# A change to a kernel

A Trainium2 kernel in Tile. Each change is traced through the code before it is run; then its result is given, and at the end why.

## The inputs

From the reference program:

~~~python
D_MODEL = 1024
BATCH = 1
SEQ = 1024
DEPTH = 1
GLA_HEADS = 4
GLA_DK = 64
GLA_DV = 128
GLA_RANK = 16
GLA_TAU = 16.0
GLA_CHUNK = 64
SGU_GROUPS = 4
SGU_DC = 128
SGU_CHUNK = 128
D_FF = 4 * D_MODEL
EPS = 1e-6
GLA_QK = GLA_HEADS * GLA_DK
GLA_V = GLA_HEADS * GLA_DV
SGU_W = SGU_GROUPS * SGU_DC
D_MIX = GLA_V + SGU_W
IN_SIZES = (GLA_QK, GLA_QK, GLA_V, GLA_V, GLA_RANK, GLA_RANK, SGU_W, SGU_W)
D_IN = GLA_QK * 2 + GLA_V * 2 + GLA_RANK * 2 + SGU_W * 2
SPLIT_POINTS = (GLA_QK, 2 * GLA_QK, 2 * GLA_QK + GLA_V, 2 * GLA_QK + 2 * GLA_V,
                2 * GLA_QK + 2 * GLA_V + GLA_RANK, 2 * GLA_QK + 2 * GLA_V + 2 * GLA_RANK,
                2 * GLA_QK + 2 * GLA_V + 2 * GLA_RANK + SGU_W)
_first_inputs = first_inputs
_narrow_inputs = first_inputs
D_MIX_2 = 2 * D_MODEL
D_SSM = D_MIX_2 // 2
SSM_HEAD_DIM = 64
SSM_HEADS = D_SSM // SSM_HEAD_DIM
SSM_GROUPS = 2
SSM_HEADS_PER_GROUP = SSM_HEADS // SSM_GROUPS
D_STATE = 128
D_CONV = 5
CHUNK = 128
def setup_inputs(seed=0):
    out = dict(first_inputs(seed))
    for name, value in second_inputs(seed + 1).items():
        if name != "x":
            out[name + "_2"] = value
    for name, value in third_inputs(seed + 2).items():
        if name != "x":
            out[name + "_3"] = value
    return out
def setup_inputs(seed=0):
    import zlib
    import numpy as np
    out = dict(_drawn_inputs(seed))
    spreads = {}
    factors = {}
    for name, (base, spread) in spreads.items():
        noise = np.random.default_rng([zlib.crc32(name.encode()), seed]).standard_normal(out[name].shape)
        drawn = base * np.exp(spread * noise) if base else spread * noise
        out[name] = __import__('jax').numpy.asarray(drawn.astype(out[name].dtype))
    for name, factor in factors.items():
        out[name] = (out[name] * factor).astype(out[name].dtype)
    return out
~~~

## The kernel

This version passes the check below. Parts that the changes do not touch are left out, as marked.

~~~python
import math
from contextlib import ExitStack
import numpy as np
import concourse.bass as bass
import concourse.tile as tile
from concourse import mybir
from concourse._compat import with_exitstack
from concourse.masks import make_identity
F32 = mybir.dt.float32
F32R = mybir.dt.float32r
BF16 = mybir.dt.bfloat16
U8 = mybir.dt.uint8
I32 = mybir.dt.int32
AF = mybir.ActivationFunctionType
OP = mybir.AluOpType
AX = mybir.AxisListType
PSUM = bass.MemoryType.PSUM
DRAM = bass.MemoryType.DRAM
S = 1024
NT = 8
ROW_BUFS = 34
LOW = 2000
A = 3
MAN = ('PE', 'DVE', 'Activation', 'Pool')
PCOLS = {}
# ... lines 26 to 34 left out
NPCOL = _n
class Kern:
    def __init__(self, ctx, tc, a):
# ... lines 38 to 41 left out
        self.cst = e(tc.tile_pool(name="cst", bufs=1))
        self.big = e(tc.tile_pool(name="big", bufs=2))
        self.rows = e(tc.tile_pool(name="rows", bufs=ROW_BUFS))
        self.sm = e(tc.tile_pool(name="sm", bufs=2))
        self.ps = e(tc.tile_pool(name="ps", bufs=2, space=PSUM))
        self.dr = e(tc.tile_pool(name="dr", bufs=1, space=DRAM))
        c = self.cst
        self.pv = c.tile([128, NPCOL], F32, name="pv")
        self.ident = c.tile([128, 128], F32, name="ident")
        make_identity(nc, self.ident)
    def consts(self):
        self.nc.sync.dma_start(self.pv, self.a["params"])
    def row(self, dt=F32, name="r", shape=(128, 1024)):
        return self.rows.tile(list(shape), dt, name=name, tag="row")
    def mm(self, shape=(128, 1024)):
        return self.ps.tile(list(shape), F32, name="mm", tag="mm")
    def tp(self, shape=(128, 4, 128)):
        return self.ps.tile(list(shape), F32, name="tp", tag="tp")
    def ax(self, shape=(128, 4, 128)):
        return self.ps.tile(list(shape), F32, name="ax", tag="ax")
    def small(self, shape, name, dt=F32, bufs=2):
        return self.sm.tile(list(shape), dt, name=name, tag=name, bufs=bufs)
    def p(self, name, i=0, n=1):
        o, w = PCOLS[name]
        return self.pv[:, o + i:o + i + n]
    def dram(self, name, shape, dt=F32):
        return self.dr.tile(list(shape), dt, name=name, tag=name)
    def bcast_row(self, name, n, off=0, dst=None):
        src = self.a[name]
        if dst is None:
            dst = self.row(name="bc_" + name)[:, :n]
        self.nc.sync.dma_start(dst, bass.AP(tensor=src.tensor, offset=src.offset + off, ap=[[0, 128], [1, n]]))
        return dst
    def weights(self, src, shape):
        nc = self.nc
        low = nc.gpsimd if self.pool_low else nc.vector
        raw = self.big.tile([128, 2048], F32, name="wraw", tag="wraw")
        nc.sync.dma_start(raw, src)
        hi = self.big.tile([128, 2048], F32R, name="whi", tag="whi")
        lo = self.big.tile([128, 2048], F32R, name="wlo", tag="wlo")
        for s in (slice(0, 1024), slice(1024, 2048)):
            nc.scalar.copy(hi[:, s], raw[:, s])
            low.tensor_sub(lo[:, s], raw[:, s], hi[:, s].bitcast(F32))
        v = lambda t: t.rearrange("p (k c) -> p k c", k=shape[0])
        return v(hi), v(lo)
    def mm3(self, out, lhs, rhs, first=True, last=True):
        t = self.nc.tensor
        t.matmul(out, lhs[0], rhs[0], start=first, stop=False)
        t.matmul(out, lhs[0], rhs[1], start=False, stop=False)
        t.matmul(out, lhs[1], rhs[0], start=False, stop=last)
    def proj_t(self, w, j, hT, m=128):
        out = self.mm((m, 1024))
        nk = len(hT)
        for h in range(2):
            for k in range(nk):
                s = slice(h * 512, h * 512 + 512)
                c = slice(j * m, j * m + m)
                self.mm3(out[:, s], (w[0][:, k, c], w[1][:, k, c]), (hT[k][0][:, s], hT[k][1][:, s]),
                         k == 0, k == nk - 1)
        return out
    def proj_t2(self, w, hT, mid=None):
        out = [self.mm(), self.mm()]
        for h in range(2):
            if h and mid:
                mid()
            s = slice(h * 512, h * 512 + 512)
            for j in range(2):
                c = slice(j * 128, j * 128 + 128)
                for k in range(8):
                    self.mm3(out[j][:, s], (w[0][:, k, c], w[1][:, k, c]), (hT[k][0][:, s], hT[k][1][:, s]), k == 0, k == 7)
        return out
    def proj_n(self, w, hT, toks, n, out=None):
        if out is None:
            out = self.mm((128, len(toks), n))
        nk = len(hT)
        for i, t in enumerate(toks):
            s = slice(t * 128, t * 128 + 128)
            for k in range(nk):
                self.mm3(out[:, i], (hT[k][0][:, s], hT[k][1][:, s]), (w[0][:, k], w[1][:, k]),
                         k == 0, k == nk - 1)
        return out
    def split(self, src, name="h", pool=False):
        hi, lo = self.row(F32R, name + "h"), self.row(F32R, name + "l")
        self.nc.scalar.copy(hi, src)
        (self.nc.gpsimd if pool else self.nc.vector).tensor_sub(lo, src, hi.bitcast(F32))
        return hi, lo
    def rsqrt(self, ssq, shape, scale, eps, name="rs"):
# ... lines 129 to 143 left out
    def rms_rows(self, X, t0, eps, out=None, n=2):
        rs = self.rms_stats(X, t0, eps, n)
        for i in range(n):
            self.nc.vector.tensor_scalar((out or X)[t0 + i], X[t0 + i], rs[:, i:i + 1], None, op0=OP.mult)
    def rms_stats(self, X, t0, eps, n=2):
        ssq = self.small([128, n], f"ssq{n}r", bufs=4)
        for i in range(n):
            self.nc.scalar.activation(self.sm.tile([128, 1024], BF16, name="junk", tag="cb"), X[t0 + i], AF.Square, accum_out=ssq[:, i:i + 1])
        return self.rsqrt(ssq, [128, n], 1.0 / 1024, eps, f"rs{n}r")
    def ln_stats(self, X, t0, eps, sums):
        m = self.small([128, 2], "lnm", bufs=4)
        self.nc.vector.tensor_scalar(m, sums, -1.0 / 1024, None, op0=OP.mult)
        ssq = self.small([128, 2], "ssq2r", bufs=4)
        for i in range(2):
            self.nc.scalar.activation(self.sm.tile([128, 1024], BF16, name="junk", tag="cb"), X[t0 + i], AF.Square, bias=m[:, i:i + 1], accum_out=ssq[:, i:i + 1])
        return m, self.rsqrt(ssq, [128, 2], 1.0 / 1024, eps, "rs2r")
    def new_hT(self):
        return [(self.row(F32R, "hTh"), self.row(F32R, "hTl")) for _ in range(8)]
    def turn(self, hT, half, xn, g, b=None):
        nc = self.nc
        xn = xn[half * 4:half * 4 + 4]
        for k in range(8):
            p = self.tp()
            for i in range(4):
                nc.tensor.transpose(p[:, i], xn[i][:, k * 128:k * 128 + 128], self.ident)
            s = slice(half * 512, half * 512 + 512)
            hi, lo = hT[k][0][:, s], hT[k][1][:, s]
            pf = p.rearrange("p a b -> p (a b)")
            gc = self.p(g, k)
            if b is None:
                nc.scalar.activation(hi, pf, AF.Copy, scale=gc)
                nc.vector.scalar_tensor_tensor(lo, pf, gc, hi.bitcast(F32), op0=OP.mult, op1=OP.subtract)
            else:
                f = self.row(name="lnf", shape=(128, 512))
                nc.scalar.activation(f, pf, AF.Identity, bias=self.p(b, k), scale=gc)
                nc.scalar.copy(hi, f)
                nc.vector.tensor_sub(lo, f, hi.bitcast(F32))
    def load_rows(self, src, ts=range(8)):
        X = []
        for t in ts:
            r = self.row(name="X")
            self.nc.sync.dma_start(r, src[t * 128:t * 128 + 128])
            X.append(r)
        return X
    def out_add(self, X, mixT, wname, g0, banks=False):
        for c in range(2):
            w = self.weights(self.a[wname][g0, c], (4, 512))
            for t0 in range(0, 8, 2):
                if banks:
                    for t in (t0, t0 + 1):
                        p = (self.ax if t % 2 else self.tp)((128, 1, 512))
                        self.proj_n(w, mixT, (t,), 512, p)
                        x = X[t][:, c * 512:c * 512 + 512]
                        self.nc.vector.tensor_add(x, p[:, 0], x)
                    continue
                p = self.proj_n(w, mixT, (t0, t0 + 1), 512)
                for i in range(2):
                    x = X[t0 + i][:, c * 512:c * 512 + 512]
                    self.nc.vector.tensor_add(x, p[:, i], x)
    def out_last(self, X, mixT, wname, done, pre, sums=None):
        w = [self.weights(self.a[wname + "_l"][i], (2, 1024)) for i in range(2)]
        for ts, ks in ((range(4), range(4)), (range(4, 8), range(2)), (range(4, 8), range(2, 4))):
            for t in ts:
                p = self.mm()
                for c in range(2):
                    s = slice(c * 512, c * 512 + 512)
                    for k in ks:
                        m = mixT[k]
                        tc = slice(t * 128, t * 128 + 128)
                        self.mm3(p[:, s], (m[0][:, tc], m[1][:, tc]), (w[k // 2][0][:, k % 2, s], w[k // 2][1][:, k % 2, s]),
                                 k == ks[0], k == ks[-1])
                if ks[-1] == 3 and sums is not None:
                    self.nc.vector.scalar_tensor_tensor(X[t], p, 0.0, X[t], op0=OP.add, op1=OP.add, accum_out=sums[:, t:t + 1])
                else:
                    self.nc.vector.tensor_add(X[t], p, X[t])
                if ks[-1] == 3:
                    done(t)
            if ks[-1] == 1:
                self.first = pre()
    def mix_load(self, d, k0):
        out = []
        for k in range(4):
            r = self.row(name="mixr")
            self.nc.sync.dma_start(r, d[k0 + k])
            out.append(r)
        return out
    def mix_rows(self, d, k0):
        return [self.split(r, "mx") for r in self.mix_load(d, k0)]
    def gate2(self, p, out):
        t = self.row(name="gt")
        self.nc.scalar.activation(t, p, AF.Tanh, scale=0.5)
        self.nc.vector.scalar_tensor_tensor(out, t, 1.0, p, op0=OP.add, op1=OP.mult)
def block(f):
    def g(K, X):
        with K.tc.tile_pool(name=f.__name__, bufs=1) as K.blk:
            return f(K, X)
    return g
@block
def block1(K, X):
    nc, a = K.nc, K.a
    hT = K.new_hT()
    mixd = K.dram("mixd1", [8, 128, 1024])
    gated = K.dram("gated1", [4, 128, 1024])
    kd, qd = K.dram("kd1", [4, 64, 1024]), K.dram("qd1", [4, 64, 1024])
    vd = K.dram("vd1", [4, 128, 8, 128])
    X, wv = [], []
# ... lines 250 to 264 left out
    waf = K.blk.tile([128, 8, 32], F32, name="waf")
    nc.sync.dma_start(waf, a["w_a1"])
    wah, wal = (K.blk.tile([128, 8, 32], F32R, name=n) for n in ("wah", "wal"))
# ... lines 268 to 270 left out
    aT = K.blk.tile([32, 1024], F32, name="aT")
    nc.scalar.copy(aT, p)
    w2 = K.blk.tile([32, 4, 128], F32, name="w2a")
# ... lines 274 to 276 left out
    scm = K.blk.tile([128, 1024], BF16, name="scm")
# ... lines 278 to 282 left out
    nc.gpsimd.iota(jp, pattern=[[1, 128]], base=0, channel_multiplier=-1, allow_small_or_imprecise_dtypes=True)
    mk = K.blk.tile([128, 2, 128], U8, name="mk1")
# ... lines 285 to 290 left out
    for dst, gi, sc in ((kd, 6, 1.0), (qd, 7, 0.125)):
        w = K.weights(a["w_in1"][gi], (8, 256))
        for j in range(2):
            p = K.proj_t(w, j, hT)
            r = K.row(name="kq")
            nc.scalar.activation(r, p, AF.Copy, scale=sc)
            nc.sync.dma_start(dst[2 * j:2 * j + 2].rearrange("h d t -> (h d) t"), r)
    v3 = lambda t: t.rearrange("p (n c) -> p n c", c=64)
    def decays(h):
        e, m = K.row(name="le"), K.row(name="lm")
        for s in range(2):
            sl = slice(s * 512, s * 512 + 512)
            p = K.ax((128, 512))
            nc.tensor.matmul(p, w2[:, h], aT[:, sl], start=True, stop=True)
            nc.scalar.activation(e[:, sl], p, AF.Abs, bias=K.p("ba", h))
            nc.vector.tensor_scalar(m[:, sl], p, K.p("ba", h), 0.0, op0=OP.add, op1=OP.min)
        nc.scalar.activation(e, e, AF.Exp, scale=-1.0)
        nc.scalar.activation(e, e, AF.Ln, bias=1.0)
        nc.vector.tensor_sub(m, m, e)
        c = K.row(name="cum")
        nc.vector.tensor_tensor_scan(c[0:64], scm[0:64], m[0:64], 0.0, op0=OP.mult, op1=OP.add)
        nc.vector.tensor_tensor_scan(c[64:128, ::-1], scm[64:128, ::-1], m[64:128, ::-1], 0.0, op0=OP.mult, op1=OP.add)
        return c
    def gla(h, c):
        kk, qq, V = K.row(name="kk"), K.row(name="qq"), K.row(name="V", shape=(128, 8, 128))
        for u in range(2):
            nc.sync.dma_start(kk[64 * u:64 * u + 64], kd[h])
            nc.sync.dma_start(qq[64 * u:64 * u + 64], qd[h])
        nc.sync.dma_start(V, vd[h])
        c3 = v3(c)
        cm, cl, dec = (K.small([128, 16], n) for n in ("cm", "cl", "dec"))
        nc.vector.tensor_copy(cm[0:64], c3[0:64, :, 32])
        nc.vector.tensor_copy(cm[64:128], c3[64:128, :, 31])
        nc.vector.tensor_copy(cl[0:64], c3[0:64, :, 63])
        nc.vector.tensor_copy(cl[64:128], c3[64:128, :, 0])
        nc.scalar.activation(dec, cl, AF.Exp, scale=1.0 / 16)
        qi, ki, kl = (K.row(name=n) for n in ("qi", "ki", "kl"))
        nc.vector.tensor_tensor(v3(kl), c3, cl[:, :, None].to_broadcast([128, 16, 64]), op=OP.subtract)
        nc.scalar.activation(kl, kl, AF.Exp, scale=-1.0 / 16)
        nc.vector.tensor_mul(kl, kl, kk)
        nc.vector.tensor_tensor(v3(qi), c3, cm[:, :, None].to_broadcast([128, 16, 64]), op=OP.subtract)
        nc.scalar.activation(ki, qi, AF.Exp, scale=-1.0 / 16)
        nc.vector.tensor_mul(ki, ki, kk)
        nc.scalar.activation(qi, qi, AF.Exp, scale=1.0 / 16)
        nc.vector.tensor_mul(qi, qi, qq)
        nc.scalar.activation(c, c, AF.Exp, scale=1.0 / 16)
        nc.gpsimd.tensor_mul(c, c, qq)
        qb = c
        kn = K.row(name="kn", shape=(128, 8, 128))
        for half in range(2):
            p = K.tp()
            for i in range(4):
                t = half * 4 + i
                nc.tensor.transpose(p[:, i], kl[:, t * 128:t * 128 + 128], K.ident)
            nc.scalar.copy(kn[:, half * 4:half * 4 + 4], p)
        kv = [K.row(name="kv", shape=(128, 8, 128)) for _ in range(2)]
        for q in range(2):
            for u in range(2):
                p = K.ax()
                pr = slice(64 * u, 64 * u + 64)
                for i in range(4):
                    t = q * 4 + i
                    nc.tensor.matmul(p[:, i], kn[pr, t], V[pr, t], start=True, stop=True)
                nc.scalar.copy(kv[q][:, u::2], p)
        AT = K.row(name="AT", shape=(128, 8, 128))
        nc.gpsimd.memset(AT, 0.0)
        for half in range(2):
            for dr in range(2):
                p = K.ax()
                for i in range(4):
                    s = slice((half * 4 + i) * 128, (half * 4 + i) * 128 + 128)
                    pr = slice(64 * dr, 64 * dr + 64)
                    nc.tensor.matmul(p[:, i], ki[pr, s], qi[pr, s], start=True, stop=True)
                nc.vector.copy_predicated(AT[:, half * 4:half * 4 + 4], mk[:, dr:dr + 1].to_broadcast([128, 4, 128]), p)
        Si = [K.row(name="Si", shape=(128, 8, 128)) for _ in range(2)]
        at = lambda L, n: L[n // 8][:, n % 8]
        nc.gpsimd.memset(at(Si, 0)[0:64], 0.0)
        nc.gpsimd.memset(at(Si, 15)[64:128], 0.0)
# ... lines 369 to 389 left out
        return on
    def gla_out(h, on):
        gt = K.row(name="gl")
        nc.sync.dma_start(gt, gated[h])
        for half in range(2):
            p = K.tp()
            for i in range(4):
                nc.tensor.transpose(p[:, i], on[:, half * 4 + i], K.ident)
            s = slice(half * 512, half * 512 + 512)
            nc.vector.scalar_tensor_tensor(gt[:, s], p.rearrange("p a b -> p (a b)"), hg[:, h:h + 1], gt[:, s], op0=OP.mult, op1=OP.mult)
        return gt
    def gates(g):
        w = K.weights(a["w_in1"][4 + g], (8, 256))
        for j in range(2):
            p = K.proj_t(w, j, hT)
            r = K.row(name="g1")
            K.gate2(p, r)
            nc.sync.dma_start(gated[2 * g + j], r)
    wsT = K.blk.tile([128, 4, 128], F32, name="wsT")
    nc.sync.dma_start(wsT, a["wsT"])
    bsB = K.blk.tile([128, 4, 128], F32, name="bsB")
    K.bcast_row("bs", 512, dst=bsB.rearrange("p a b -> p (a b)"))
    sv = [K.row(name="sv", shape=(128, 2, 512)) for _ in range(4)]
    def sgu_v(g):
        w = K.weights(a["w_in1"][g], (8, 256))
        for q in range(2):
            p = K.proj_n(w, hT, range(q * 4, q * 4 + 4), 256)
            for i in range(2):
                nc.scalar.activation(sv[q * 2 + i][:, :, g * 256:g * 256 + 256], p[:, 2 * i:2 * i + 2], AF.Gelu)
    def sgu_norm():
        for r in range(4):
            f = sv[r].rearrange("p a (g c) -> p (a g) c", g=4)
            sq = K.row(name="svsq", shape=(128, 8, 128))
            nc.gpsimd.tensor_mul(sq, f, f)
            ssq = K.small([128, 8], "ssq8")
            nc.vector.tensor_reduce(ssq, sq, axis=AX.X, op=OP.add)
            rs = K.rsqrt(ssq, [128, 8], 1.0 / 128, 1e-6, "rs8")
            nc.vector.tensor_tensor(f, f, rs[:, :, None].to_broadcast([128, 8, 128]), op=OP.mult)
    def sgu(n):
        w = K.weights(a["w_in1"][2 + n], (8, 256))
        for j in range(2):
            g = 2 * n + j
            p = K.proj_t(w, j, hT)
            su = K.row(name="su")
            nc.scalar.activation(su, p, AF.Gelu)
            mx = K.row(name="sgu")
            for h in range(2):
                p = K.ax()
                for i in range(4):
                    t = h * 4 + i
                    nc.tensor.matmul(p[:, i], sv[t // 2][:, t % 2, g * 128:g * 128 + 128], wsT[:, g], start=True, stop=True)
                o = mx[:, h * 512:h * 512 + 512]
                nc.vector.scalar_tensor_tensor(o.rearrange("p (a b) -> p a b", a=4), p, K.p("sgug", g),
                                               bsB[:, g:g + 1].to_broadcast([128, 4, 128]), op0=OP.mult, op1=OP.add)
            nc.gpsimd.tensor_mul(mx, mx, su)
            nc.sync.dma_start(mixd[4 + g], mx)
    C = [decays(0), decays(1)]
    gates(0)
    o = gla(0, C[0])
    sgu_v(0)
    sgu_v(1)
    sgu_norm()
    mix = [gla_out(0, o)]
    C.append(decays(2))
    o = gla(1, C[1])
    sgu(0)
    gates(1)
    mix.append(gla_out(1, o))
    C.append(decays(3))
    o = gla(2, C[2])
    sgu(1)
    mix.append(gla_out(2, o))
    o = gla(3, C[3])
    X = K.load_rows(a["x"])
    K.out_add(X, K.mix_rows(mixd, 4), "w_out1", 1)
    mix.append(gla_out(3, o))
    xn = {}
    def done(t):
        if t == 5:
            K.turn(hT, 0, [xn[i] for i in range(4)], "nmlp")
        if t % 2:
            for i in (t - 1, t):
                xn[i] = K.row(name="xn")
            K.rms_rows(X, t - 1, 1e-6, xn)
    def mlp1(u):
        return K.weights(a["w_mlp1"][u], (8, 256))
    mix = [K.split(m, "mx") for m in mix]
    del hT
    hT = K.new_hT()
    K.out_last(X, mix, "w_out1", done, lambda: mlp1(0))
    K.dbg("x_mix", X)
    del mix
    for g in range(8):
        h1 = []
        for u in range(2):
            w = mlp1(2 * g + u) if g + u else K.first
            first = K.proj_t2(w, hT, lambda: K.turn(hT, 1, [xn.pop(i, None) for i in range(8)], "nmlp")) if g + u == 0 else None
            for j in range(2):
                p = first[j] if first else K.proj_t(w, j, hT)
                r, s = K.row(name="mr"), K.row(name="ms")
                hi, lo = K.row(F32R, "m1h"), K.row(F32R, "m1l")
# ... lines 491 to 493 left out
                nc.vector.tensor_sub(lo, s, hi.bitcast(F32))
                h1.append((hi, lo))
        if g < 7:
            K.out_add(X, h1, "w_mlp2", g, banks=True)
    del hT
    return X, h1
ALPHA = 2.0 ** 0.25
LAM_INIT = 0.8 - 0.6 * math.exp(0.0)
def token_sums(K, sq, ones):
    p = K.ax((128, 8, 1))
    for t in range(8):
        K.nc.tensor.matmul(p[:, t], sq[:, t * 128:t * 128 + 128], ones[:, 0:1], start=True, stop=True)
    return p[:, :, 0]
def spread(K, f, hf):
    p = K.ax()
    for j in range(4):
        K.nc.tensor.matmul(p[:, j], f[:, hf * 4 + j:hf * 4 + j + 1].to_broadcast([128, 128]), K.ident, start=True, stop=True)
    return p.rearrange("p a b -> p (a b)")
@block
def block2(K, X):
    nc, a = K.nc, K.a
    X, h1 = X
# ... lines 516 to 520 left out
    sums = K.blk.tile([128, 8], F32, name="sums")
    hT = K.new_hT()
    def done(t):
        if t == 5:
            K.turn(hT, 0, X, "leg", "leb")
        if t % 2:
            rs = K.rms_stats(X, t - 1, 1e-6)
            for i in range(2):
                x = X[t - 1 + i]
                nc.vector.scalar_tensor_tensor(x, x, rs[:, i:i + 1], gB, op0=OP.mult, op1=OP.mult, accum_out=sums[:, t - 1 + i:t + i])
            m, rs = K.ln_stats(X, t - 1, 1e-5, sums[:, t - 1:t + 1])
            for i in range(2):
                x = X[t - 1 + i]
                nc.vector.tensor_scalar(x, x, m[:, i:i + 1], rs[:, i:i + 1], op0=OP.add, op1=OP.mult)
    K.out_last(X, h1, "w_mlp2", done, lambda: K.weights(a["w_xbc"][4], (8, 256)))
    del h1
    def second():
        K.turn(hT, 1, X, "leg", "leb")
        for t in range(8):
            nc.gpsimd.tensor_mul(X[t], X[t], gA)
            nc.gpsimd.tensor_add(X[t], X[t], bA)
            nc.sync.dma_start(hd[t], X[t])
    xd = K.dram("xd", [8, 128, 1024])
    cwh = K.blk.tile([128, 72], F32, name="cwh")
# ... lines 545 to 547 left out
    BN = [K.row(name="BN", shape=(128, 4, 2, 128)) for _ in range(2)]
# ... lines 549 to 585 left out
    sb = lambda n: K.blk.tile([128, 8, 32], F32, name=n)
    dt, acs, dec, wst, eac = sb("dt"), sb("acs"), sb("dec"), sb("wst"), sb("eac")
    waf = K.blk.tile([128, 8, 32], F32, name="waf")
    nc.sync.dma_start(waf, a["w_dt"])
    wah, wal = (K.blk.tile([128, 8, 32], F32R, name=n) for n in ("wah", "wal"))
# ... lines 591 to 598 left out
    pb = K.blk.tile([128, 32 + 32 + 16], F32, name="pb")
# ... lines 600 to 622 left out
    nc.gpsimd.iota(jp, pattern=[[1, 128]], base=0, channel_multiplier=-1, allow_small_or_imprecise_dtypes=True)
    tri = K.blk.tile([128, 2, 128], F32, name="tri")
    nc.vector.tensor_scalar(tri[:, 0], jp, 0.0, None, op0=OP.is_ge)
    nc.vector.tensor_scalar(tri[:, 1], jp, 0.0, None, op0=OP.is_le)
    ones = K.blk.tile([128, 128], F32, name="ones")
# ... lines 628 to 670 left out
    sg = K.blk.tile([128, 1], F32, name="sgl")
# ... lines 672 to 674 left out
    lam = K.blk.tile([128, 2], F32, name="lam")
# ... lines 676 to 678 left out
    nlam = K.blk.tile([128, 1], F32, name="nlam")
    nc.vector.scalar_tensor_tensor(nlam, lam[:, 1:2], -LAM_INIT, lam[:, 0:1], op0=OP.add, op1=OP.subtract)
    dist = K.blk.tile([128, 1920], mybir.dt.float16, name="dist")
    for s in range(2):
        jt = K.row(name="jt", shape=(128, 960))
        nc.gpsimd.iota(jt, pattern=[[1, 960]], base=960 * s - 896, channel_multiplier=-1, allow_small_or_imprecise_dtypes=True)
# ... lines 685 to 688 left out
    mixd = K.dram("mixd2", [16, 128, 1024])
    def z_group(g):
        w = K.weights(a["w_z"][g], (8, 256))
        for q in range(2):
            p = K.proj_n(w, hT, range(q * 4, q * 4 + 4), 256)
            r = K.row(name="z", shape=(128, 4, 256))
            K.gate2(p.rearrange("p a b -> p (a b)"), r.rearrange("p a b -> p (a b)"))
            nc.sync.dma_start(zd[q * 4:q * 4 + 4].rearrange("t p c -> p t c")[:, :, g * 256:g * 256 + 256], r)
# ... lines 697 to 726 left out
    ssg = K.blk.tile([128, 8], F32, name="ssg")
    nc.vector.tensor_scalar(ssg, K.p("ssg", 0, 8), 0.5, None, op0=OP.mult)
    def ssd_chunk(c):
# ... lines 730 to 759 left out
        for g in range(2):
            M = []
            for d in range(2):
                R = K.row(name="R", shape=(128, 8, 128))
# ... lines 764 to 798 left out
    def load_ops(h):
        out, raw, parts = [], [], []
        def loads():
            for r in range(2):
                if h:
                    t = K.big.tile([128, 2, 1024], F32, name="qk", tag="wlo")
                    f = [t[:, 0], t[:, 1]]
                else:
                    f = [K.row(name="qk") for _ in range(2)]
                for i, d in enumerate((qd, kd)):
                    for u in range(2):
                        nc.sync.dma_start(f[i][64 * u:64 * u + 64], d[h][64 * r:64 * r + 64])
                raw.append(f)
        def query(r):
            q = K.row(F32R, "Q")
            nc.scalar.copy(q, raw[r][0])
            nc.gpsimd.tensor_sub(q[64:128], raw[r][0][64:128], q[64:128].bitcast(F32))
            out.append((q,))
        def key(r):
            out[r] += K.split(raw[r][1], "K", pool=True)
        def value():
            v = K.row(name="vv", shape=(128, 8, 128))
            nc.sync.dma_start(v, vd[h])
            out.append(v)
# ... lines 823 to 833 left out
    def scores(i, r):
        h, qt = divmod(i, 8)
        q, kh, kl = ops[h][r]
        p = K.mm()
        ql = q[:, qt * 128:qt * 128 + 128]
        for s in range(2):
            ks = slice(s * 512, s * 512 + 512)
            nc.tensor.matmul(p[:, ks], ql, kh[:, ks], start=True, stop=False)
            nc.tensor.matmul(p[:, ks], ql, kl[:, ks], start=False, stop=True)
        S[i, r] = p
    def least(i, r):
        h, qt = divmod(i, 8)
        p = S.pop((i, r))
        e = K.row(name="sc")
        mn = K.small([128, 1], f"mn{r}", bufs=4)
        nc.vector.tensor_tensor_reduce(e, p, dist[:, 896 - qt * 128:1920 - qt * 128], scale=2.0 ** -(h + 1), scalar=3.0e38,
                                       op0=OP.add, op1=OP.min, accum_out=mn)
        E.setdefault(i, []).append((e, mn))
    def exps(i, r):
        h, qt = divmod(i, 8)
        e, mn = E[i][r]
        nc.scalar.activation(e, e, AF.Exp, scale=-1.0, bias=mn, accum_out=Zs[h][:, qt, r:r + 1])
    def combine(i):
        h, qt = divmod(i, 8)
        e0, e1 = (x[0] for x in E.pop(i))
        Z = K.small([128, 1], "Z", bufs=4)
# ... lines 860 to 871 left out
    def turn(i, s):
        if i % 2 == 0 and s == 0:
            wT[i // 2] = K.big.tile([128, 8, 256], F32, name="wT", tag="whi")
        p = K.tp()
        for b in range(4):
            kt = s * 4 + b
            nc.tensor.transpose(p[:, b], W[i][:, kt * 128:kt * 128 + 128], K.ident)
        if s:
            del W[i]
        nc.scalar.copy(wT[i // 2][:, s * 4:s * 4 + 4, i % 2 * 128:i % 2 * 128 + 128], p)
    def values(n, s):
        h = n // 4
        if s == 0:
            pv[n] = K.ax((128, 256))
        for kt in range(s * 4, s * 4 + 4):
            nc.tensor.matmul(pv[n], ops[h][2][:, kt], wT[n][:, kt], start=kt == 0, stop=kt == 7)
        if s:
            if n % 4 == 0:
                oT[h] = K.row(name="oT")
            nc.scalar.copy(oT[h][:, n % 4 * 256:n % 4 * 256 + 256], pv.pop(n))
            del wT[n]
# ... lines 893 to 916 left out
    W, Zs, oT, E, S, wT, pv, ends, mix = {}, {}, {}, {}, {}, {}, {}, [], []
    with K.tc.manual_schedule(engines={getattr(mybir.EngineType, e) for e in MAN}):
        scores(0, 0)
        for i in range(64 + A + 12):
            if i == 58:
                X = K.load_rows(hd.rearrange("t p c -> (t p) c"))
# ... lines 923 to 966 left out
def block3(K, X):
    nc, a = K.nc, K.a
    X, mix = X
    xd = K.dram("xd3", [8, 128, 1024])
    yd, cgd, hgd = (K.dram(n, [8, 128, 1024]) for n in ("yd3", "cgd3", "hgd3"))
    mixd = K.dram("mixd3", [8, 128, 1024])
    gB, bB = K.bcast_row("ln_g2", 1024), K.bcast_row("ln_b2", 1024)
    sums = K.blk.tile([128, 8], F32, name="sums3")
    hT = K.new_hT()
    def done(t):
        if t == 5:
            K.turn(hT, 0, X, "ln3")
        if t % 2:
            m, rs = K.ln_stats(X, t - 1, 1e-5, sums[:, t - 1:t + 1])
            for i in range(2):
                x = X[t - 1 + i]
                nc.vector.scalar_tensor_tensor(x, x, m[:, i:i + 1], gB, op0=OP.add, op1=OP.mult)
                nc.vector.scalar_tensor_tensor(x, x, rs[:, i:i + 1], bB, op0=OP.mult, op1=OP.add)
                nc.sync.dma_start(xd[t - 1 + i], x)
            K.rms_rows(X, t - 1, 1e-6)
    K.out_last(X, mix, "w_out2", done, lambda: K.weights(a["w_c"][0], (8, 256)), sums)
    del mix
    lbt = K.blk.tile([128, 4, 8], F32, name="lbt")
    l0, l1 = K.p("lb", 0, 8), K.p("lb", 8, 8)
# ... lines 991 to 996 left out
    nc.vector.tensor_mul(lbt[:, 0:2], lbt[:, 0:2], lbt[:, 2:3].to_broadcast([128, 2, 8]))
    lb, oml = lbt[:, 0], lbt[:, 1]
    ong = K.blk.tile([128, 8], F32, name="ong")
    nc.vector.tensor_scalar(ong, K.p("on", 0, 8), 0.25, None, op0=OP.mult)
    ctr = K.blk.tile([128, 128], F32, name="ctr")
    nc.vector.tensor_scalar(ctr, K.ident, 1.0 / 128, None, op0=OP.subtract)
    ones = K.blk.tile([128, 32], F32, name="ones3")
    nc.gpsimd.memset(ones, 1.0)
    lvm = K.blk.tile([128, 6, 512], U8, name="lvm")
    jx, js, jt = (K.row(name=n, shape=(128, 512)) for n in ("jx", "js", "jt"))
    for l in range(6):
        m = 1 << l
        nb = 64 // m
        nc.gpsimd.iota(jx.rearrange("p (a b c) -> p a b c", a=8, b=nb), pattern=[[0, 8], [2 * m, nb], [0, m]], base=0,
                       channel_multiplier=-1, allow_small_or_imprecise_dtypes=True)
        nc.vector.tensor_scalar(js, jx, 0.0, None, op0=OP.is_le)
        nc.vector.tensor_scalar(jt, jx, float(-m), None, op0=OP.is_gt)
        nc.vector.tensor_tensor(lvm[:, l], js, jt, op=OP.mult)
    def conv_in(j):
        w = K.weights(a["w_c"][j], (8, 256)) if j else K.first
        pv, pg = K.proj_t2(w, hT, None if j else lambda: K.turn(hT, 1, X, "ln3"))
        v = K.row(name="cv3")
        nc.scalar.activation(v, pg, AF.Sigmoid)
        nc.vector.tensor_mul(v, pv, v)
        wc = lambda i: K.p("cw3", 31 * j + i)
        y = K.row(name="cy3")
        with K.tc.high_priority(offset=-LOW):
            nc.scalar.activation(y, v, AF.Identity, scale=wc(30), bias=K.p("cb3", j))
            for i in range(30):
                o = 30 - i
                nc.vector.scalar_tensor_tensor(y[:, o:], v[:, :1024 - o], wc(i), y[:, o:], op0=OP.mult, op1=OP.add)
        return y
    def conv_out(j, y):
        sq = K.row(name="csq")
        for s in range(2):
            p = K.ax((128, 512))
            sl = slice(s * 512, s * 512 + 512)
            nc.tensor.matmul(p, ctr, y[:, sl], start=True, stop=True)
            nc.scalar.copy(y[:, sl], p)
            nc.scalar.activation(sq[:, sl], p, AF.Square)
        rs = K.rsqrt(token_sums(K, sq, ones), [128, 8], 1.0 / 128, 1e-6, "rs8")
        for hf in range(2):
            sl = slice(hf * 512, hf * 512 + 512)
            nc.vector.tensor_tensor(y[:, sl], spread(K, rs, hf), y[:, sl], op=OP.mult)
        nc.scalar.activation(y, y, AF.Identity, scale=K.p("cng", j), bias=K.p("cnb", j))
        nc.scalar.activation(sq, y, AF.Tanh, scale=0.5)
        nc.vector.scalar_tensor_tensor(y, sq, 1.0, y, op0=OP.add, op1=OP.mult)
        nc.sync.dma_start(yd[j], y)
    def gate_group(name, g, dst):
        w = K.weights(a[name][g], (8, 256))
        for j in range(2):
            p = K.proj_t(w, j, hT)
            r = K.row(name="g3")
            K.gate2(p, r)
            nc.sync.dma_start(dst[2 * g + j], r)
    def hgrn_v(g):
        w = K.weights(a["w_hi"][g], (8, 256))
        V = [K.row(name="v3", shape=(128, 4, 2, 128)) for _ in range(2)]
        for q in range(2):
            p = K.proj_n(w, hT, range(q * 4, q * 4 + 4), 256)
            nc.scalar.copy(V[q].rearrange("p a b c -> p (a b c)"), p.rearrange("p a b -> p (a b)"))
        return V
    def hgrn(h, V):
        vt = lambda t: V[t // 4][:, t % 4, h % 2]
        w = K.weights(a["w_hqf"][h], (8, 256))
        p = K.proj_t(w, 0, hT)
        q = K.row(name="q3")
        K.gate2(p, q)
        p = K.proj_t(w, 1, hT)
        F, k, G = K.row(name="F"), K.row(name="k3"), K.row(name="G")
# ... lines 1067 to 1070 left out
        AT = K.row(name="AT3", shape=(128, 8, 128))
        for half in range(2):
            p = K.ax()
            for i in range(4):
                s = slice((half * 4 + i) * 128, (half * 4 + i) * 128 + 128)
                nc.tensor.matmul(p[:, i], k[:, s], q[:, s], start=True, stop=True)
            nc.vector.tensor_tensor(AT[:, half * 4:half * 4 + 4], p, K.ident[:, None, :].to_broadcast([128, 4, 128]), op=OP.mult)
        nc.gpsimd.memset(G, 1.0)
        for l in range(6):
            m = 1 << l
            b4 = lambda t: t.rearrange("p (n u m) -> p n u m", u=2, m=m)
            Qx = K.row(name="Qx", shape=(128, 512))
            Q3 = Qx.rearrange("p (n m) -> p n m", m=m)
# ... lines 1084 to 1107 left out
        for qq in range(2):
# ... lines 1109 to 1119 left out
        for half in range(2):
            p = K.ax()
            for i in range(4):
                t = half * 4 + i
                nc.tensor.matmul(p[:, i], AT[:, t], vt(t), start=True, stop=False, skip_group_check=True)
                for u in range(2):
                    n = 2 * t + u
                    if n:
                        nc.tensor.matmul(p[64 * u:64 * u + 64, i], q[:, n * 64:n * 64 + 64], at(kv, n - 1), start=False, stop=True, skip_group_check=True)
            nc.scalar.copy(on[:, half * 4:half * 4 + 4], p)
        sq = K.row(name="sq3", shape=(128, 8, 128))
        nc.gpsimd.tensor_mul(sq, on, on)
# ... lines 1132 to 1136 left out
        nc.sync.dma_start(gt, hgd[h])
        mx = K.row(name="mx3")
        for half in range(2):
            p = K.tp()
            for i in range(4):
                nc.tensor.transpose(p[:, i], on[:, half * 4 + i], K.ident)
            s = slice(half * 512, half * 512 + 512)
            nc.vector.scalar_tensor_tensor(mx[:, s], p.rearrange("p a b -> p (a b)"), ong[:, h:h + 1], gt[:, s], op0=OP.mult, op1=OP.mult)
        nc.sync.dma_start(mixd[h], mx)
    for g in range(4):
        y0 = conv_in(2 * g)
        V = hgrn_v(g)
        gate_group("w_hg", g, hgd)
        if g:
            conv_out(2 * g - 1, y1)
        hgrn(2 * g, V)
        y1 = conv_in(2 * g + 1)
        gate_group("w_cg", g, cgd)
        conv_out(2 * g, y0)
        hgrn(2 * g + 1, V)
    conv_out(7, y1)
    yT = []
    for j in range(8):
        r = K.row(name="yr")
        nc.sync.dma_start(r, yd[j])
        yT.append(K.split(r, "y"))
    X = []
    mixT = []
    for t in range(8):
        r = K.row(name="X")
        nc.sync.dma_start(r, xd[t])
        X.append(r)
    for g in range(4):
        w = K.weights(a["w_pw2"][g], (8, 256))
        for j in range(2):
            b = 2 * g + j
# ... lines 1173 to 1180 left out
    mix = K.mix_rows(mixd, 4)
    del hT, yT, mixT
    hT = K.new_hT()
    xn = {}
    def done(t):
        if t == 5:
            K.turn(hT, 0, [xn[i] for i in range(4)], "peg")
        if t % 2:
            for i in (t - 1, t):
                xn[i] = K.row(name="xn")
            K.rms_rows(X, t - 1, 1e-6, xn)
    def pg(g):
        return K.weights(a["w_pg"][g], (8, 256))
    K.out_last(X, mix, "w_out3", done, lambda: pg(0))
    del mix
    wp, pT = [], []
    def gate(w, q):
        s = K.row(name="pgs", shape=(128, 4, 256))
        nc.scalar.activation(s, K.proj_n(w, hT, range(q * 4, q * 4 + 4), 256), AF.Sigmoid)
        return s
    def embed(p, t, cs):
        for k in range(2):
            K.mm3(p, (pT[k][0][:, t * 128:t * 128 + 128], pT[k][1][:, t * 128:t * 128 + 128]),
                  (wp[k][0][:, cs], wp[k][1][:, cs]), k == 0, k == 1)
    def add(s, g, q):
        cs = slice(g * 256, g * 256 + 256)
        p = K.mm((128, 4, 256))
        for i in range(4):
            embed(p[:, i], q * 4 + i, cs)
        nc.vector.tensor_mul(s, p, s)
        for i in range(4):
            x = X[q * 4 + i][:, cs]
            nc.gpsimd.tensor_add(x, x, s[:, i])
    w = [K.first, pg(1)]
    s = [gate(w[g], 0) for g in range(2)]
    K.turn(hT, 1, [xn.pop(i, None) for i in range(8)], "peg")
    for l, src in ((wp, "w_pp"), (pT, "pT")):
        r = K.big.tile([128, 2, 1024], F32, name="wpp", tag="wraw")
# ... lines 1219 to 1227 left out
    gB = K.bcast_row("final_g3", 1024, dst=K.big.tile([128, 1024], F32, name="gB3", tag="wraw"))
# ... lines 1229 to 1245 left out
def _cols(w, order, n=256):
    w = w.reshape(8, 128, w.shape[-1])
    return np.ascontiguousarray(np.stack([w[:, :, c:c + n].transpose(1, 0, 2).reshape(128, 8 * n) for c in order]))
def _rows4(w):
    g = w.shape[0] // 512
    w = w.reshape(g, 4, 128, 2, 512)
    return np.ascontiguousarray(w.transpose(0, 3, 2, 1, 4).reshape(g, 2, 128, 2048))
def _rows2(w):
    return np.ascontiguousarray(w.reshape(2, 2, 128, 1024).transpose(0, 2, 1, 3).reshape(2, 128, 2048))
def _kcol(v):
    return v.reshape(-1, 128).T
def layout(i):
    i = {k: np.asarray(v) for k, v in i.items()}
    o = {}
    o["x"] = np.ascontiguousarray(i["x"][0])
    w = i["w_in"][0]
    o["w_in1"] = _cols(w, [2080, 2336, 1568, 1824, 1024, 1280, 256, 0, 512, 768])
    o["w_a1"] = np.ascontiguousarray(w[:, 1536:1568].reshape(8, 128, 32).transpose(1, 0, 2))
    o["w_a2f"] = np.ascontiguousarray(i["w_a2_fwd"][0].reshape(16, 4, 64))
    o["w_a2b"] = np.ascontiguousarray(i["w_a2_bwd"][0].reshape(16, 4, 64))
    o["wsT"] = np.ascontiguousarray(i["w_s"][0].transpose(2, 0, 1))
    o["bs"] = np.ascontiguousarray(i["b_s"][0].reshape(-1))
    o["w_out1"] = _rows4(i["w_out"][0])
    o["w_out1_l"] = _rows2(i["w_out"][0][0:512])
    o["w_mlp1"] = _cols(i["w_mlp1"][0], range(0, 4096, 256))
    o["w_mlp2"] = _rows4(i["w_mlp2"][0])
    o["w_mlp2_l"] = _rows2(i["w_mlp2"][0][3584:4096])
    o["final_norm_g"] = np.ascontiguousarray(i["final_norm_g"])
    w = i["w_in_2"][0]
    o["w_z"] = _cols(w, range(0, 1024, 256))
    o["w_xbc"] = _cols(w, range(1024, 2560, 256))
    o["w_dt"] = np.ascontiguousarray(w[:, 2560:2592].reshape(8, 128, 32).transpose(1, 0, 2))
    for n, c in (("q", 2592), ("k", 3616), ("v", 4640), ("g", 5664)):
        o["w_" + n] = _cols(w, range(c, c + 1024, 256))
    o["w_out2"] = _rows4(i["w_out_2"][0])
    o["w_out2_l"] = _rows2(i["w_out_2"][0][1536:2048])
    o["ln_emb_g"], o["ln_emb_b"] = i["ln_emb_g_2"], i["ln_emb_b_2"]
    o["dt_bias"] = np.concatenate([i["dt_bias_fwd_2"][0], i["dt_bias_bwd_2"][0]])
# ... lines 1284 to 1294 left out
    o["w_cg"] = _cols(w, range(2048, 3072, 256))
    o["w_hi"] = _cols(w, range(5120, 6144, 256))
    o["w_hg"] = _cols(w, range(6144, 7168, 256))
    o["w_pw2"] = _cols(i["w_pw2_3"][0], range(0, 1024, 256))
# ... lines 1299 to 1323 left out
def tile_three_blocks(ctx, tc, a):
    K = Kern(ctx, tc, a)
    K.dbg = lambda name, X: None
    X = block1(K, None)
    X = block2(K, X)
    block3(K, X)
def kernel(**inputs):
# ... lines 1331 to 1334 left out
    for name, v in layout(inputs).items():
        v = np.ascontiguousarray(v)
        arrays[f"in_{name}_dram"] = v
        a[name] = nc.dram_tensor(f"in_{name}_dram", v.shape, mybir.dt.from_np(v.dtype), kind="ExternalInput").ap()
    a["out"] = nc.dram_tensor("out_0_dram", (S, 1024), F32, kind="ExternalOutput").ap()
# ... lines 1340 to 1344 left out
~~~

## The check

Each version is built for the chip and then run in the instruction-level simulator with its race detector on. The run must end, and the outputs must be finite and agree with the reference within bounds. A version can fail by a data race, a semaphore race, a deadlock, NaN or inf, wrong values, a read of memory that it has not written, or a refusal by the build. The simulator fills memory that was never written with NaN and refuses most reads of bytes that still belong to an earlier tile. Tile gives a tile its slot at its first write; tiles of one tag take their slots in the order in which the code first writes them, while other ready work may be reordered; a deadlock over slots is found when the kernel is built. The race detector takes semaphore waits and drains, with what follows from them, as order. Queue order serves between TensorE's matmuls and transposes, except in the row-tile case below; on another engine it does not order a compute instruction's write after an earlier compute instruction's read, whatever the distance. It also counts as data races, when nothing orders them, two engines on one PSUM bank and 32-partition quadrant, reads included; two matmuls from different row tiles of one tiling mode into one bank and quadrant; and two Pool instructions in which different Q7 cores both read or both write the same 16 partitions, the cores being counted from each operand's start partition. A wait on an engine's compute instruction covers its earlier compute instructions. Most reads of SBUF or PSUM bytes last written under another tensor's name are refused, padding included.

## Change 1, to the kernel above

~~~diff
--- before.py
+++ after.py
@@ -217,7 +217,8 @@
                 else:
                     self.nc.vector.tensor_add(X[t], p, X[t])
                 if ks[-1] == 3:
-                    done(t)
+                    with self.tc.high_priority():
+                        done(t)
             if ks[-1] == 1:
                 self.first = pre()
     def mix_load(self, d, k0):
@@ -311,12 +312,14 @@
         nc.vector.tensor_tensor_scan(c[0:64], scm[0:64], m[0:64], 0.0, op0=OP.mult, op1=OP.add)
         nc.vector.tensor_tensor_scan(c[64:128, ::-1], scm[64:128, ::-1], m[64:128, ::-1], 0.0, op0=OP.mult, op1=OP.add)
         return c
-    def gla(h, c):
+    def gla_load(h):
         kk, qq, V = K.row(name="kk"), K.row(name="qq"), K.row(name="V", shape=(128, 8, 128))
         for u in range(2):
             nc.sync.dma_start(kk[64 * u:64 * u + 64], kd[h])
             nc.sync.dma_start(qq[64 * u:64 * u + 64], qd[h])
         nc.sync.dma_start(V, vd[h])
+        return kk, qq, V
+    def gla_prep(c, kk, qq):
         c3 = v3(c)
         cm, cl, dec = (K.small([128, 16], n) for n in ("cm", "cl", "dec"))
         nc.vector.tensor_copy(cm[0:64], c3[0:64, :, 32])
@@ -335,7 +338,8 @@
         nc.vector.tensor_mul(qi, qi, qq)
         nc.scalar.activation(c, c, AF.Exp, scale=1.0 / 16)
         nc.gpsimd.tensor_mul(c, c, qq)
-        qb = c
+        return dec, qi, ki, kl
+    def gla(h, qb, V, dec, qi, ki, kl):
         kn = K.row(name="kn", shape=(128, 8, 128))
         for half in range(2):
             p = K.tp()
@@ -443,26 +447,39 @@
                                                bsB[:, g:g + 1].to_broadcast([128, 4, 128]), op0=OP.mult, op1=OP.add)
             nc.gpsimd.tensor_mul(mx, mx, su)
             nc.sync.dma_start(mixd[4 + g], mx)
-    C = [decays(0), decays(1)]
+    C, L, o, mix = [None] * 4, [None] * 4, [None] * 4, []
+    def start(h):
+        C[h] = decays(h)
+        L[h] = gla_load(h)
+    def run(h):
+        P = gla_prep(C[h], *L[h][:2])
+        o[h] = gla(h, C[h], L[h][2], *P)
+        C[h] = L[h] = None
+    def end(h):
+        mix.append(gla_out(h, o[h]))
+        o[h] = None
+    start(0)
     gates(0)
-    o = gla(0, C[0])
+    run(0)
+    start(1)
     sgu_v(0)
+    end(0)
+    run(1)
+    start(2)
     sgu_v(1)
     sgu_norm()
-    mix = [gla_out(0, o)]
-    C.append(decays(2))
-    o = gla(1, C[1])
+    end(1)
+    run(2)
     sgu(0)
+    start(3)
+    end(2)
     gates(1)
-    mix.append(gla_out(1, o))
-    C.append(decays(3))
-    o = gla(2, C[2])
+    run(3)
     sgu(1)
-    mix.append(gla_out(2, o))
-    o = gla(3, C[3])
     X = K.load_rows(a["x"])
-    K.out_add(X, K.mix_rows(mixd, 4), "w_out1", 1)
-    mix.append(gla_out(3, o))
+    end(3)
+    K.out_add(X, [K.split(m, "mx") for m in mix], "w_out1", 0)
+    mix = K.mix_rows(mixd, 4)
     xn = {}
     def done(t):
         if t == 5:
@@ -473,7 +490,6 @@
             K.rms_rows(X, t - 1, 1e-6, xn)
     def mlp1(u):
         return K.weights(a["w_mlp1"][u], (8, 256))
-    mix = [K.split(m, "mx") for m in mix]
     del hT
     hT = K.new_hT()
     K.out_last(X, mix, "w_out1", done, lambda: mlp1(0))
@@ -1003,18 +1019,19 @@
     ones = K.blk.tile([128, 32], F32, name="ones3")
     nc.gpsimd.memset(ones, 1.0)
     lvm = K.blk.tile([128, 6, 512], U8, name="lvm")
-    jx, js, jt = (K.row(name=n, shape=(128, 512)) for n in ("jx", "js", "jt"))
-    for l in range(6):
-        m = 1 << l
-        nb = 64 // m
-        nc.gpsimd.iota(jx.rearrange("p (a b c) -> p a b c", a=8, b=nb), pattern=[[0, 8], [2 * m, nb], [0, m]], base=0,
-                       channel_multiplier=-1, allow_small_or_imprecise_dtypes=True)
-        nc.vector.tensor_scalar(js, jx, 0.0, None, op0=OP.is_le)
-        nc.vector.tensor_scalar(jt, jx, float(-m), None, op0=OP.is_gt)
-        nc.vector.tensor_tensor(lvm[:, l], js, jt, op=OP.mult)
-    def conv_in(j):
+    def level_masks():
+        jx, js, jt = (K.row(name=n, shape=(128, 512)) for n in ("jx", "js", "jt"))
+        for l in range(6):
+            m = 1 << l
+            nb = 64 // m
+            nc.gpsimd.iota(jx.rearrange("p (a b c) -> p a b c", a=8, b=nb), pattern=[[0, 8], [2 * m, nb], [0, m]], base=0,
+                           channel_multiplier=-1, allow_small_or_imprecise_dtypes=True)
+            nc.vector.tensor_scalar(js, jx, 0.0, None, op0=OP.is_le)
+            nc.vector.tensor_scalar(jt, jx, float(-m), None, op0=OP.is_gt)
+            nc.vector.tensor_tensor(lvm[:, l], js, jt, op=OP.mult)
+    def conv_in(j, mid=None):
         w = K.weights(a["w_c"][j], (8, 256)) if j else K.first
-        pv, pg = K.proj_t2(w, hT, None if j else lambda: K.turn(hT, 1, X, "ln3"))
+        pv, pg = K.proj_t2(w, hT, mid)
         v = K.row(name="cv3")
         nc.scalar.activation(v, pg, AF.Sigmoid)
         nc.vector.tensor_mul(v, pv, v)
@@ -1049,12 +1066,12 @@
             r = K.row(name="g3")
             K.gate2(p, r)
             nc.sync.dma_start(dst[2 * g + j], r)
-    def hgrn_v(g):
-        w = K.weights(a["w_hi"][g], (8, 256))
-        V = [K.row(name="v3", shape=(128, 4, 2, 128)) for _ in range(2)]
-        for q in range(2):
+    def hgrn_v(g, w=None, qs=(0, 1)):
+        w = w or K.weights(a["w_hi"][g], (8, 256))
+        V = [K.row(name="v3", shape=(128, 4, 2, 128)) for q in qs]
+        for q in qs:
             p = K.proj_n(w, hT, range(q * 4, q * 4 + 4), 256)
-            nc.scalar.copy(V[q].rearrange("p a b c -> p (a b c)"), p.rearrange("p a b -> p (a b)"))
+            nc.scalar.copy(V[q - qs[0]].rearrange("p a b c -> p (a b c)"), p.rearrange("p a b -> p (a b)"))
         return V
     def hgrn(h, V):
         vt = lambda t: V[t // 4][:, t % 4, h % 2]
@@ -1143,9 +1160,20 @@
             s = slice(half * 512, half * 512 + 512)
             nc.vector.scalar_tensor_tensor(mx[:, s], p.rearrange("p a b -> p (a b)"), ong[:, h:h + 1], gt[:, s], op0=OP.mult, op1=OP.mult)
         nc.sync.dma_start(mixd[h], mx)
+    V = [K.row(name="v3", shape=(128, 4, 2, 128))]
+    def mid():
+        w = K.weights(a["w_hi"][0], (8, 256))
+        for i in range(2):
+            p = K.ax((128, 2, 256))
+            K.proj_n(w, hT, (2 * i, 2 * i + 1), 256, p)
+            nc.scalar.copy(V[0][:, 2 * i:2 * i + 2].rearrange("p a b c -> p (a b c)"), p.rearrange("p a b -> p (a b)"))
+        K.turn(hT, 1, X, "ln3")
+        V.append(w)
     for g in range(4):
-        y0 = conv_in(2 * g)
-        V = hgrn_v(g)
+        y0 = conv_in(2 * g, None if g else mid)
+        V = hgrn_v(g) if g else V[:1] + hgrn_v(0, V[1], (1,))
+        if not g:
+            level_masks()
         gate_group("w_hg", g, hgd)
         if g:
             conv_out(2 * g - 1, y1)
@@ -1266,7 +1294,7 @@
     o["wsT"] = np.ascontiguousarray(i["w_s"][0].transpose(2, 0, 1))
     o["bs"] = np.ascontiguousarray(i["b_s"][0].reshape(-1))
     o["w_out1"] = _rows4(i["w_out"][0])
-    o["w_out1_l"] = _rows2(i["w_out"][0][0:512])
+    o["w_out1_l"] = _rows2(i["w_out"][0][512:1024])
     o["w_mlp1"] = _cols(i["w_mlp1"][0], range(0, 4096, 256))
     o["w_mlp2"] = _rows4(i["w_mlp2"][0])
     o["w_mlp2_l"] = _rows2(i["w_mlp2"][0][3584:4096])
~~~

### Trace

1. The hunks, in order.
- `out_last`: `done(t)` runs under `self.tc.high_priority()`. It touches small tiles, `cb` junk, `tp` banks and `hT` rows.
- `gla` is split into `gla_load` (rows kk, qq, V from kd, qd, vd), `gla_prep` (cm, cl, dec, qi, ki, kl, and c in place) and `gla(h, qb, V, dec, qi, ki, kl)`.
- The block1 schedule is rewritten with `start`, `run` and `end`. The order of `gates`, `sgu_v`, `sgu`, `gla_out` and the decays changes, which touches the `row` tag, `ax`/`mm`/`tp` and DRAM `gated1`, `kd1`, `qd1`, `vd1`, `mixd1`.
- `out_add` now takes the gla rows with `w_out1` group 0, `out_last` takes `mixd[4:8]`, and the early split of mix is removed.
- `level_masks` becomes a function called once, and `conv_in` takes `mid`.
- `hgrn_v` takes `w` and `qs`.
- `mid()` does V[0] through two `ax` tiles, then `turn`, and appends the weights.
- The host layout of `w_out1_l` becomes rows 512:1024.

2. `done` at high priority. Could slots be taken out of code order? Tiles of one tag are still first written in code order. At t=5 of the last pass the live rows are X 8, mix[2:4] 4 (mix[0:2] were last read in the `range(2)` pass), xn 4 and new hT 16, in all 32 of 34. xn[4] and xn[5] follow the turn, by which time xn[0..3] have had their last read. The data dependencies stay, since priority only chooses among ready work. Closed.

3. The `gla` split. `dec, qi, ki, kl` come back in that order and arrive as `*P` after `h, C[h], L[h][2]`, so qb = c, V = L[2], dec, qi, ki, kl all match. `c` holds exp(c/16)*qq, as `qb` did. Some body lines are left out (369 to 389). The names they could need (qb, V, dec) are parameters; `c3`, `cm`, `cl`, `kk` and `qq` are no longer locals there, and whether the unseen lines use them cannot be told. Nothing is inferred from that.

4. `dec` slots. The small tag `dec` has 2 buffers. `run(h)` creates and consumes its own dec, so at most one is live in code order. Closed by `o[h] = gla(h, C[h], L[h][2], *P)`, directly after `P = gla_prep(...)`.

5. Rows in block1, counted by last access. hT takes 16.
- `start(0)`: C, kk, qq, V make 20. `gates(0)` adds r and gt, 22. `run(0)` adds qi, ki, kl, 23, and later leaves on0, 17.
- Middle: `start(1)` makes 21 and `sgu_v(0)` first writes all four sv, 25. `end(0)` peaks at 26 and leaves 25. `run(1)` peaks at 28 and leaves hT 16, sv 4, mix 1, on1, 22. `start(2)` makes 26, the svsq row 27, and `run(2)` with two mix rows peaks at 16+4+2+4+3=29.
- Last: `start(3)` with on2 makes 27, `end(2)` 28, `gates(1)` 29, and `run(3)` 16+4+3+4+3=30.

Inside gla the live set after prep is V, c, qi, ki, kl plus kn, and later V, c, kv 2, AT, Si 2, which is never above the 7 of prep. The maximum of 30 up to `run(3)` is below 34, so no slot cycle appears in this part.

6. DRAM sources for the early loads. `gla_load(h)` reads `kd[h]`, `qd[h]` and `vd[h]`. The loop `for dst, gi, sc in ((kd, 6, 1.0), (qd, 7, 0.125))` writes all four heads of kd and qd before the schedule starts. The writes to vd lie in left-out lines before it, and the schedule moves none of them. The only visible sources whose writer moves relative to the reader are `gated` and `mixd`.

7. `mixd`. `sgu(n)` writes `mixd[4+g]` for g=2n and 2n+1. `sgu(0)` and `sgu(1)` both precede `mix = K.mix_rows(mixd, 4)`, which reads 4 to 7. Closed. For sv, `sgu_v(0)`, `sgu_v(1)` and `sgu_norm()` all precede `sgu(0)`, which reads columns 0:256 of each half. Also in order.

8. `gated`. Does every `gla_out(h)` follow the write of `gated[h]`? The writer is `nc.sync.dma_start(gated[2 * g + j], r)`: `gates(0)` writes entries 0 and 1, `gates(1)` entries 2 and 3. The reader is `nc.sync.dma_start(gt, gated[h])` in `gla_out`.
- `end(0)` reads entry 0 after `gates(0)`. In order.
- `end(1)` reads entry 1 after `gates(0)`. In order.
- `end(2)` reads entry 2. The new lines run `sgu(0)`, `start(3)`, `end(2)`, `gates(1)`, so no write of `gated[2]` precedes this read in code.
- `end(3)` reads entry 3 after `gates(1)`. In order.

In the version before, `gates(1)` came before `gla_out(1, o)` and well before `gla_out(2, o)`. The reorder has put the read ahead of its only writer.

9. Could dependency tracking repair this? The tracker makes a read wait for writes already recorded. When `end(2)` is traced, only entries 0 and 1 of `gated1` have been written. The later write of entry 2 becomes a write after that read, so it is ordered behind it. The load thus fetches 128 x 1024 floats that nothing has written on any schedule. It is ordered, so it is no race. `gated1` is allocated once under its own tag, so no earlier contents are legitimate. The memory holds the NaN fill, and if nothing refused the load, `scalar_tensor_tensor(gt[:, s], ..., gt[:, s], mult, mult)` would carry it into mix[2], then through `out_add` into X.

10. Out weights. `out_add(..., "w_out1", 0)` uses `_rows4` group 0, rows 0:512, the gla half. `w_out1_l` is now `[512:1024]`, which matches mixd 4 to 7. The two sums swap order only. Values agree.

11. Block3 `mid`. PSUM: `proj_t2` holds both `mm` tiles (4 banks), `mid` uses `ax` (128,2,256), one bank each with two buffers, and `turn` uses `tp`. 4+2+2=8 banks. `mid` runs at h=1 and reads hT columns 0:512 (tokens 0 to 3), filled by `turn(hT, 0, ...)` in `done`. Weights: K.first and the `w_hi` set fill the 2 buffers of `whi` and `wlo`; the next set is `w_hg`, after `hgrn_v(0, V[1], (1,))` has finished with its `w`. With qs=(1,), V has one row and `V[q - qs[0]]` is index 0. `V[:1] + ...` gives two rows. Legal and in bounds.

12. `level_masks` writes `lvm` before the first `hgrn(0, V)` reads it, with 3 temporary rows on top of about 20. Closed by its call straight after `hgrn_v`.

13. Weighing. Slots, banks, weights and block3 hold on the printed lines. The fault in step 8 is certain on every schedule: `end(2)` loads `gated[2]` before `gates(1)` has produced it. It is met in block1. NaN downstream would be only its consequence, and would be the name if the checker noticed values before the unwritten read. The forecast is a read of never-written memory.

Verdict before the run: it reads memory that it has not written, or goes out of bounds (chance of passing: 2 in 100).

### Result

The version produced NaN or inf.

~~~text
NonfiniteError: gated1_98 has 131072 nan elements, 100%
~~~

## Trying a fix

Step 8 found this fault. The message's gated1_98 is the DRAM tile gated1, and 131072 is 128 x 1024, the one entry gated[2] that end(2) loads before gates(1) writes it. The value check named the fill NaN, as all 100% of that entry.

~~~diff
--- before.py
+++ after.py
@@ -473,6 +473,6 @@
     sgu(0)
     start(3)
+    gates(1)
     end(2)
-    gates(1)
     run(3)
     sgu(1)
~~~

With gates(1) traced first, the load of gated[2] waits for its write, and end(3) still follows it. After start(3) the live rows are hT 16, sv 4, mix 2, the output of run(2) and four new ones, 27; gates(1) makes 29, end(2) 28, and run(3) still peaks at 30 of 34. No PSUM tag or weight set stays open across the swap. What remains is a second fault hidden behind the first, in left-out lines or block3. Chance of passing: 88 in 100.

The patched version passed the check.

The run confirms that writing `gated[2]` before `end(2)` loads it removes the NaN; the patched version was not run on a chip. The swap cures the fault, and the wait that it must add is that of the load of `gated[2]` for its write. In code order it gives up only the place of `end(2)` ahead of `gates(1)`. Moving `gates(1)` up to directly after `end(1)` should serve too, but was not run. The other hunks passed together, none tested alone.

## Why change 1 failed

The rule comes from the code: a DRAM buffer must be written, in code order, before it is loaded, because a write traced later can only be ordered behind the read. In the kernel before, `gates(1)` stood before `gla_out(1, o)` and `gla_out(2, o)`, which protected the load. A chip would be harmed too: head 2 would be multiplied by whatever that DRAM held.

The trace in hindsight. Step 8 decided it, and step 9 rightly adds that no tracked dependency can mend this. The simulator surfaced the unwritten read as NaN in `gated1` itself, the naming that step 13 allowed for, while its forecast was a read of never-written memory. The spread into mix[2] and X that step 9 describes was not shown.

The patched version keeps every other hunk, so the `dec` slots, the swapped `w_out1` halves, `mid` in block3, `level_masks` and the priority change passed together in the simulator. Its row order differs slightly from step 5's, with the same peak of 30 by that count. Step 3 left the unseen body of `gla` open, step 5's bound of 7 rows inside `gla` leans on the same lines, and step 6's writes to `vd` are also left out. The pass shows no fault in any of these, though it does not confirm the row count itself.

To carry over. When a phase schedule is reordered around DRAM scratch buffers, list for each indexed load the call that writes that index, and check that the writer comes first in code order. Dependency tracking orders a later write behind the read instead of repairing it.
